# A change to a kernel

A Trainium2 kernel in raw Bass. Each change is traced through the code before it is run; then its result is given, and at the end why.

## The inputs

From the reference program:

~~~python
D_MODEL = 2048
BATCH = 1
SEQ = 128
DEPTH = 1
DEC_BATCH = 1
DEC_SEQ = 128
PAST_LEN = 128
GRID_W = 64
GLA_W = D_MODEL // 2
CONV_W = D_MODEL - GLA_W
GLA_HEADS = 4
DV_HEAD = GLA_W // GLA_HEADS
DK_HEAD = DV_HEAD // 2
GLA_DK = GLA_HEADS * DK_HEAD
GATE_RANK = 16
GATE_TAU = 16.0
CHUNK = 64
CONV_K = 31
N_EXPERTS = 16
N_GROUPS = 4
EXPERTS_PER_GROUP = N_EXPERTS // N_GROUPS
TOP_K = 2
MOE_FF = D_MODEL // 2
EXPERT_BLOCK = 128
DEEPNORM_ALPHA = (2 * DEPTH) ** 0.25
DEEPNORM_BETA = (8 * DEPTH) ** -0.25
EPS = 1e-5
V_START = 2 * GLA_DK
V_END = V_START + GLA_W
SPLIT_POINTS = (GLA_DK, 2 * GLA_DK, V_END, V_END + GLA_W, V_END + GLA_W + GATE_RANK, V_END + GLA_W + 2 * GATE_RANK)
IN_COLS = SPLIT_POINTS[-1] + 2 * CONV_W
kernel_name = 'hybrid_gla_conformer_moe_diffusion_step'
~~~

The reference program's inputs, by name, type and shape:

~~~text
x_prompt: float32 [1, 128, 2048]
x_sample: float32 [1, 128, 2048]
state_gla: float32 [1, 1, 2, 4, 128, 256]
c: float32 [1, 2048]
c_ctx: float32 [2048]
w_mod: float32 [1, 2048, 12288]
b_mod: float32 [1, 12288]
w_in: float32 [1, 2048, 5152]
w_gate_up: float32 [1, 2, 16, 512]
b_gate: float32 [1, 2, 512]
gla_norm_g: float32 [1, 1024]
w_dw: float32 [1, 31, 1024]
b_dw: float32 [1, 1024]
conv_ln_g: float32 [1, 1024]
conv_ln_b: float32 [1, 1024]
w_out: float32 [1, 2048, 2048]
ln1_g: float32 [1, 2048]
ln1_b: float32 [1, 2048]
ln2_g: float32 [1, 2048]
ln2_b: float32 [1, 2048]
w_router: float32 [2048, 16]
b_router: float32 [16]
w_e_gate: float32 [1, 16, 2048, 1024]
w_e_up: float32 [1, 16, 2048, 1024]
w_e_down: float32 [1, 16, 1024, 2048]
~~~

## The kernel

This version passes the check below. Parts that the changes do not touch are left out, as marked.

~~~python
from contextlib import ExitStack
import concourse.bass as bass
from concourse import mybir
ALU = mybir.AluOpType
ACT = mybir.ActivationFunctionType
F32 = mybir.dt.float32
I32 = mybir.dt.int32
U32 = mybir.dt.uint32
AX = mybir.AxisListType
P = 128
G = 2
D = 2048
KT = D // P
BANK = 512
NQ = D // BANK
HEADS, DK, DV = 4, 128, 256
HALF = 64
CAP = 128
BLK = 32
NBLK = CAP // BLK
GLA_W = CONV_W = 1024
CC = CONV_W // P
TAPS, PAD = 31, 15
RANK = 16
NE, NGRP, PER = 16, 4, 4
FF = 1024
FT = FF // P
EPS = 1e-5
ALPHA = 2.0 ** 0.25
TAU = 16.0
QSCALE = DK ** -0.5
SLOTS = 8
UNIT = 2048
SEG_UNITS = KT
PASS_UNITS = 8
PASSES_IN = 5
PASS_COL = (4128, 3104, 0, 1024, 2048)
Z_COL = 3072
GATE_BANKS = {1: (1, 2), 0: (2, 3)}
U_BANKS = (5, 6, 0, 5)
H2T_BANKS = (0, 1, 2, 7)
STEP_UNITS = 24
PRE_UNITS = 6 * SEG_UNITS + (PASSES_IN + 2) * PASS_UNITS
MAX_EXTRA = G * P * 2 // (CAP + 1)
NSTEP = NE + MAX_EXTRA
C_ID, C_INCF, C_RESTF, C_INCB, C_RESTB, C_BEFORE, C_ONES, C_IOTA, C_SEL = [P * i for i in range(9)]
C_SUM = C_SEL + 8 * P
C_KEY = C_SUM + 2
C_J = C_KEY + 32
C_EXP = C_J + 16 * MAX_EXTRA
C_OFF = C_EXP + NSTEP + 1
C_END = C_OFF + NSTEP + 1
def hybrid_step(nc, x_prompt, x_sample, state_gla, c, c_ctx, w_mod, b_mod, w_in, w_gate_up, b_gate,
# ... lines 54 to 56 left out
    with ExitStack() as ctx:
        def sb(name, shape, dt=F32):
            return ctx.enter_context(nc.sbuf_tensor(name, shape, dt))
        def sem(name):
            return ctx.enter_context(nc.semaphore(name))
        ps = [ctx.enter_context(nc.psum_tensor(f"bank{i}", [P, BANK], F32)) for i in range(8)]
        ring = sb("ring", [P, SLOTS, UNIT])
        xres = sb("xres", [P, G, D])
        hT = sb("hT", [P, KT, G * P])
        arena = sb("arena", [P, 5 * 2048])
        work = sb("work", [P, 10720])
        const = sb("const", [P, C_END])
        modrow = sb("modrow", [P, 4, BANK])
        lnrow = sb("lnrow", [P, 2, BANK])
        condT = sb("condT", [P, KT, 32])
        gcol = sb("gcol", [P, 3, CC])
# ... lines 73 to 78 left out
        small = sb("small", [P, 64])
        stats = sb("stats", [P, G, NQ, 6])
# ... lines 81 to 83 left out
        def part(t, at, *dims):
            n = 1
            for d in dims:
                n *= d
            v = t[:, at:at + n]
            if len(dims) == 2:
                return v.rearrange("p (a b) -> p a b", a=dims[0])
            if len(dims) == 3:
                return v.rearrange("p (a b c) -> p a b c", a=dims[0], b=dims[1])
            return v
        qk = part(arena, 0, G, 1024)
        vv = part(arena, 2048, G, 1024)
        rs = part(arena, 4096, G, 1024)
        uu = part(arena, 6144, G, 1024)
        convacc = part(arena, 6144, CC, G, P)
        gg = part(arena, 8192, G, 2, BANK)
        wz = part(arena, 0, KT, 32)
        zT = part(arena, 2048, 256)
        wgu = part(arena, 5120, 2, BANK)
        taprow = part(arena, 4096, 1024)
        posb = part(arena, 6144, D)
        rows = arena[0:88, 8192:8192 + P]
        h2 = part(arena, 0, G, D)
        acc = part(arena, 4096, G, D)
        g1b = part(arena, 4096, G, D)
# ... lines 109 to 119 left out
        UW = P + 2 * PAD
# ... lines 121 to 124 left out
        G2b = part(work, 0, G, D)
        B2b = part(work, 4096, G, D)
        XT = part(work, 0, KT, CAP)
# ... lines 128 to 135 left out
        ident = const[:, C_ID:C_ID + P]
        incl = [const[:, C_INCF:C_INCF + P], const[:, C_INCB:C_INCB + P]]
        rest = [const[:, C_RESTF:C_RESTF + P], const[:, C_RESTB:C_RESTB + P]]
        before = const[:, C_BEFORE:C_BEFORE + P]
        ones = const[:, C_ONES:C_ONES + P]
        iota = const[:, C_IOTA:C_IOTA + P]
        pick = lambda g, q: const[:, C_SEL + (2 * q + g) * P:C_SEL + (2 * q + g + 1) * P]
# ... lines 143 to 154 left out
            "xT_ps", "xT_evacuated", "modpart_evacuated", "modcol_ps", "bcol_ready", "modcol_ready",
            "h1_prompt", "h1_sample")]
        seg_out, seg_add, seg_dve = [sem(n) for n in ("seg_out", "seg_added", "seg_evacuated")]
        z_ps, z_ev, gate_ps, gate_out, gate_rdy = [sem(n) for n in (
            "z_ps", "z_evacuated", "gate_ps", "gate_out", "gate_ready")]
        ev = [sem(f"pass{i}_evacuated") for i in range(PASSES_IN)]
        uT_ps, uT_ev, conv_c, back_ps, back_var, back_ev = [sem(n) for n in (
            "uT_ps", "uT_evacuated", "conv_chain", "conv_back_ps", "conv_var", "conv_normed")]
        a_ps, a_exp, a_rdy, at_ps, at_ev, kv_ps, kv_ev, kv2_ps, o_ps, o_sq, o_rdy = [sem(n) for n in (
            "decays_ps", "decays_exp", "qk_decayed", "attn_ps", "attn_masked", "kv_ps", "state_mid", "kv2_ps",
            "o_ps", "o_rms", "o_ready")]
        fin_rdy, state_out = sem("final_state_ready"), sem("state_out")
        yT_ps, yT_ev, cT_ps, cT_ev = [sem(n) for n in ("yT_ps", "yT_evacuated", "cT_ps", "cT_evacuated")]
        bc_ps, bc_ev, row2 = [sem(n) for n in ("bcast_ps", "bcast_evacuated", "ln1_mod_rows")]
        m_ev, ln_v, ln_s, xn_rdy, h2_rdy, h2T_ps, h2T_v, h2T_s, lg_ps = [sem(n) for n in (
            "m_evacuated", "ln1_var", "ln1_sd", "x_normed", "h2_ready", "h2T_ps", "h2T_dve", "h2T_act", "logits_ps")]
        lmax, lexp, sel_rdy, rk_ps, tab_rdy = [sem(n) for n in (
            "logit_max", "logit_exp", "selected", "rank_ps", "steps_ready")]
        dch, ach = sem("dve_chain"), sem("act_chain")
        st_onehot, st_sel, st_gath, st_wTp, st_wN, st_wT, st_xv, st_xa = [sem(n) for n in (
# ... lines 175 to 183 left out
        def pass_bank(p, i):
            return (4 * p + i) % 7
        def pass_end(p):
            return 2 * SEG_UNITS + PASS_UNITS + 2 * PASS_UNITS * p - (1 if p else 0)
        def seg_slice(q):
            return slice(32 * q, 32 * q + 32)
        def for_steps(eng, expert, blocks):
            eng.wait_ge(tab_rdy, 1)
            with eng.Fori(0, NSTEP) as t:
                go = eng.value_load(steps[0:1, 3, bass.ds(t, 1)], min_val=0, max_val=1)
                with eng.If(go > 0):
                    nb = eng.value_load(steps[0:1, 1, bass.ds(t, 1)], min_val=1, max_val=NBLK)
                    b0 = eng.value_load(steps[0:1, 2, bass.ds(t, 1)], min_val=0, max_val=NBLK * NSTEP)
                    expert(t, b0)
                    for v in range(1, NBLK + 1):
                        with eng.If(nb == v):
                            blocks(t, b0, v)
# ... lines 201 to 204 left out
            def unit(dst, src):
                nonlocal n
                if n >= SLOTS:
                    sp.wait_ge(used, n - SLOTS + 1)
                sp.dma_start(dst, src).then_inc(slot[n % SLOTS], 16)
                n += 1
            def segment(s, kts=range(KT)):
                for kt in kts:
                    unit(ring[:, n % SLOTS, :], wmod2[kt * P:(kt + 1) * P, s * D:(s + 1) * D])
            def first_mod(qb):
                for s in range(2):
                    for u in range(4):
                        unit(ring[:, n % SLOTS, :].rearrange("p (i n) -> p i n", i=4),
                             wmod2[u * 512:(u + 1) * 512, s * D + qb * BANK:s * D + (qb + 1) * BANK]
                             .rearrange("(i p) n -> p i n", i=4))
            def wide_pass(w, col, us=range(PASS_UNITS), seg=None, kt0=0):
                for i, u in enumerate(us):
                    unit(ring[:, n % SLOTS, :].rearrange("p (i n) -> p i n", i=2),
                         w[u * 256:(u + 1) * 256, col:col + 1024].rearrange("(i p) n -> p i n", i=2))
                    if seg is not None:
                        segment(seg, [kt0 + i])
# ... lines 226 to 262 left out
            def gates(g):
                for d in range(2):
                    pool.wait_ge(gate_out, 4 * (1 - g) + 2 * d + 2)
                    nc.gpsimd.tensor_tensor(gg[:, g, d, :], gg[:, g, d, :], grelu[:, d, :], ALU.add).then_inc(gate_rdy, 1)
            def add_segment(s):
                pool.wait_ge(seg_out, s - 1)
                nc.gpsimd.tensor_tensor(modrow[:, s - 2, :], modrow[:, s - 2, :], segrow, ALU.add).then_inc(seg_add, 1)
# ... lines 270 to 286 left out
        def _(act):
            n = 0
            def link(ins):
                nonlocal n
                n += 1
                ins.then_inc(ach, 1)
                act.wait_ge(ach, n)
# ... lines 294 to 328 left out
            def evac(p, dst, func):
                act.wait_ge(used, pass_end(p))
                for g in range(G):
                    for hf in range(2):
                        nc.scalar.activation(dst[:, g, hf * BANK:(hf + 1) * BANK],
                                             ps[pass_bank(p, 2 * g + hf)][:, :], func).then_inc(ev[p], 1)
            evac(0, sig, ACT.Sigmoid)
            act.wait_ge(z_ps, 1)
            nc.scalar.copy(zT[0:32, :], ps[6][0:32, 0:256]).then_inc(z_ev, 1)
            def gates(g, banks):
                if g == 0:
                    act.wait_ge(gate_rdy, 2)
                for d in range(2):
                    dst = gg[:, g, d, :]
                    act.wait_ge(gate_ps, 2 * (1 - g) + d + 1)
                    nc.scalar.activation(grelu[:, d, :], ps[banks[d]][:, :], ACT.Relu, scale=-1.0).then_inc(gate_out, 1)
                    link(nc.scalar.activation(dst, ps[banks[d]][:, :], ACT.Abs))
                    link(nc.scalar.activation(dst, dst, ACT.Exp, scale=-1.0))
                    nc.scalar.activation(dst, dst, ACT.Ln, bias=ones[:, 0:1]).then_inc(gate_out, 1)
            def segment_out(s):
                act.wait_ge(used, pass_end(2 * s - 2) + 1)
                if s == 3:
                    act.wait_ge(seg_add, 1)
                nc.scalar.copy(segrow, ps[7][:, :]).then_inc(seg_out, 1)
            gates(1, GATE_BANKS[1])
            evac(2, qk, ACT.Copy)
            segment_out(2)
            gates(0, GATE_BANKS[0])
            evac(3, vv, ACT.Copy)
            evac(4, rs, ACT.Silu)
            segment_out(3)
            for gi, g in enumerate((1, 0)):
                if gi:
                    act.wait_ge(o_ps, 2)
                else:
                    act.wait_ge(gate_rdy, 4)
                    act.wait_ge(seg_add, 2)
                for d in range(2):
                    act.wait_ge(a_ps, 6 * gi + 1 + d)
                    nc.scalar.activation(qTt[:, d], ps[2 + d][:, :].rearrange("p (h t) -> p h t", h=HEADS),
                                         ACT.Exp).then_inc(a_exp, 1)
                    nc.scalar.activation(kTt[:, d], ps[2 + d][:, :].rearrange("p (h t) -> p h t", h=HEADS),
                                         ACT.Exp, scale=-1.0).then_inc(a_exp, 1)
                    act.wait_ge(a_ps, 6 * gi + 3 + d)
                    nc.scalar.activation(kdec[:, d, :], ps[4 + d][:, :], ACT.Exp).then_inc(a_exp, 1)
                if g == 0:
                    for i in range(4):
                        act.wait_ge(kv_ps, 4 + i + 1)
                        nc.scalar.copy(smid[:, i // 2, 2 * (i % 2):2 * (i % 2) + 2, :],
                                       ps[4 + i][:, :].rearrange("p (h v) -> p h v", h=2)).then_inc(kv_ev, 1)
                for h in range(HEADS):
                    act.wait_ge(o_ps, 2 * gi + h // 2 + 1)
                    link(nc.scalar.activation(junk[:, 0:DV], ps[2 + h // 2][:, (h % 2) * DV:(h % 2 + 1) * DV],
                                              ACT.Square, accum_out=small[:, 4 * g + h:4 * g + h + 1]))
                nc.scalar.activation(small[:, 16 + 4 * g:20 + 4 * g], small[:, 4 * g:4 * g + 4], ACT.Sqrt,
                                     bias=small[:, 63:64], scale=1.0 / DV).then_inc(o_sq, 1)
            act.wait_ge(fin_rdy, 8)
            act.dma_start(new_state[0, 0].rearrange("d h k v -> k d h v"), s0).then_inc(state_out, 16)
            act.wait_ge(back_var, 1)
            nc.scalar.activation(small[:, 32:34], small[:, 28:30], ACT.Sqrt, bias=small[:, 63:64]).then_inc(o_sq, 1)
            for i in range(G * CC):
                g, cc = divmod(i, CC)
                act.wait_ge(cT_ps, i // 4 + 1)
                nc.scalar.activation(hT[:, CC + cc, g * P:(g + 1) * P], ps[(6, 7, 0, 1)[i // 4]][:, (i % 4) * P:(i % 4 + 1) * P],
                                     ACT.Silu, bias=gcol[:, 2, cc:cc + 1], scale=gcol[:, 1, cc:cc + 1]).then_inc(cT_ev, 1)
            for i in range(24):
                dst = (g1b, G2b, B2b)[i // 8]
                g, q = divmod(i % 8, NQ)
                act.wait_ge(bc_ps, i + 1)
                if i == 8:
                    act.wait_ge(cT_ps, 4)
                    act.wait_ge(state_out, 16)
                nc.scalar.copy(dst[:, g, q * BANK:(q + 1) * BANK], ps[4 + i % 4][:, :]).then_inc(bc_ev, 1)
            for g in range(G):
                act.wait_ge(ln_v, g + 1)
                nc.scalar.activation(small[:, 40 + g:41 + g], small[:, 37 + 2 * g:38 + 2 * g], ACT.Sqrt,
                                     bias=small[:, 63:64]).then_inc(ln_s, 1)
                for b in range(2):
                    act.wait_ge(h2T_ps, 4 * g + 2 * b + 2)
# ... lines 408 to 413 left out
            for g in range(G):
                nc.scalar.activation(rt[:, 1, g * NE:(g + 1) * NE], rt[:, 0, g * NE:(g + 1) * NE], ACT.Exp,
                                     bias=small[:, 44 + g:45 + g], accum_out=small[:, 48 + g:49 + g]).then_inc(lexp, 1)
            def expert(t, b0):
                for i in (1, 3):
                    act.wait_ge(st_gath, t * 4 + (i + 1))
                    nc.scalar.copy(XT[:, 4 * i:4 * i + 4, :],
                                   ps[i][:, :].rearrange("p (k s) -> p k s", k=4)).then_inc(st_xa, 1)
                act.wait_ge(st_wTp, t + 1)
                nc.scalar.copy(wselN, ps[4][:, 0:256].rearrange("p (g t) -> p g t", g=G)).then_inc(st_wN, 1)
            def blocks(t, b0, v):
                act.wait_ge(used, t * STEP_UNITS + (PRE_UNITS + 16))
# ... lines 426 to 453 left out
        def _(pe):
# ... lines 455 to 457 left out
            def arrive():
                pe.wait_ge(slot[n % SLOTS], 16 * (n // SLOTS + 1))
# ... lines 460 to 467 left out
            def seg_units(bank, kts):
                nonlocal n
                for kt in kts:
                    arrive()
                    for q in range(NQ):
                        last = mm(ps[bank][seg_slice(q), :], condT[:, kt, :],
                                  ring[:, n % SLOTS, q * BANK:(q + 1) * BANK], start=(kt == 0), stop=(kt == KT - 1))
                    last.then_inc(used, 1)
                    n += 1
            def first_mod(qb):
                nonlocal n
                for s in range(2):
                    if qb:
                        pe.wait_ge(part_ev, 2 * qb - 1 + s)
                    for u in range(4):
                        arrive()
                        for i in range(4):
                            last = mm(ps[4 + s][seg_slice(i), :], condT[:, 4 * u + i, :],
                                      ring[:, n % SLOTS, i * BANK:(i + 1) * BANK], start=(u == 0), stop=(u == 3))
                        last.then_inc(used, 1)
                        n += 1
            def mod_columns(qb):
                if qb:
                    pe.wait_ge(col_rdy, qb)
                for s in range(2):
                    pe.wait_ge(part_ev, 2 * qb + s + 1)
                    for j in range(NQ):
                        c0 = 8 * s + 2 * j
                        last = mm(ps[6][:, c0:c0 + 2], modpart[:, s, j * P:(j + 1) * P], const[:, C_SUM:C_SUM + 2],
                                  start=True, stop=True)
                last.then_inc(col_ps, 1)
            def wide_pass(bank, us=range(PASS_UNITS), before=None, after=None):
                nonlocal n
                for u in us:
                    arrive()
                    for i in range(2):
                        kt = 2 * u + i
                        for k in range(4):
                            if before and kt == 0:
                                before(k)
                            g, hf = divmod(k, 2)
                            last = mm(ps[bank[k]][:, :], hT[:, kt, g * P:(g + 1) * P],
                                      ring[:, n % SLOTS, i * 1024 + hf * BANK:i * 1024 + (hf + 1) * BANK],
                                      start=(kt == 0), stop=(kt == KT - 1))
                    last.then_inc(used, 1)
                    n += 1
                    if after:
                        after(u)
# ... lines 516 to 545 left out
            def gates(g, banks):
                for d in range(2):
                    mm(ps[banks[d]][:, :], zT[:, g * P:(g + 1) * P], wgu[:, d, :], start=True, stop=True).then_inc(gate_ps, 1)
            def u_transposed():
                pe.wait_ge(ev[1], 4)
                for i in range(G * CC):
                    g, cc = divmod(i, CC)
                    b = i // 4
                    if i == 12:
                        pe.wait_ge(uT_ev, 1)
                    last = tr(ps[U_BANKS[b]][:, (i % 4) * P:(i % 4 + 1) * P], uu[:, g, cc * P:(cc + 1) * P], ident)
                    if i % 4 == 3:
                        last.then_inc(uT_ps, 1)
            for p in range(1, PASSES_IN):
                def free_bank(k):
# ... lines 561 to 564 left out
                    if p >= 2 and k == 0:
                        pe.wait_ge(ev[p - 2], 4)
                    if p == 2 and k == 0:
                        pe.wait_ge(gate_out, 4)
                    if p == 3 and k == 0:
                        pe.wait_ge(uT_ev, 4)
                    if p == 4 and k == 0:
                        pe.wait_ge(gate_out, 8)
                    if k == 3:
                        pe.wait_ge(ev[p - 1], 1)
                def after(u):
                    s = 2 + (p - 1) // 2
# ... lines 577 to 581 left out
                    if p == 1 and u == 2:
                        pe.wait_ge(ev[0], 4)
                        pe.wait_ge(z_ev, 1)
                        pe.wait_ge(s_wgu, 48)
                        gates(1, GATE_BANKS[1])
                    if p == 2 and u == 1:
                        u_transposed()
                    if p == 3 and u == 1:
                        pe.wait_ge(ev[2], 4)
                        gates(0, GATE_BANKS[0])
                wide_pass([pass_bank(p, i) for i in range(4)], before=free_bank, after=after)
            def half_segment(k):
                seg_units(0, range(4 * k, 4 * k + 4))
            def decays(gi, g):
                if gi == 0:
                    pe.wait_ge(gate_rdy, 4)
                    pe.wait_ge(ev[4], 4)
                    pe.wait_ge(seg_out, 2)
                else:
                    pe.wait_ge(o_rdy, 4)
                    pe.wait_ge(kv_ev, 8)
                for d in range(2):
                    for h in range(HEADS):
                        last = mm(ps[2 + d][:, h * P:(h + 1) * P], gg[:, g, d, h * P:(h + 1) * P], incl[d],
                                  start=True, stop=True)
                    last.then_inc(a_ps, 1)
                for d in range(2):
                    mm(ps[4 + d][:, :], rest[d], gg[:, g, d, :], start=True, stop=True).then_inc(a_ps, 1)
                for i in range(2):
                    for h in range(HEADS):
                        last = tr(ps[6 + i][:, h * P:(h + 1) * P], qk[:, g, i * 512 + h * P:i * 512 + (h + 1) * P], ident)
                    last.then_inc(a_ps, 1)
            def kv(g, chunk, signal):
                for d in range(2):
                    r = slice(HALF * chunk[d], HALF * chunk[d] + HALF)
                    for h in range(HEADS):
                        last = mm(ps[4 + 2 * d + h // 2][:, (h % 2) * DV:(h % 2 + 1) * DV],
                                  kdec[r, d, h * P:(h + 1) * P], vv[r, g, h * DV:(h + 1) * DV], start=True, stop=True)
                        if h % 2:
                            last.then_inc(signal, 1)
            def scores(gi, g):
                pe.wait_ge(a_rdy, 8 * (gi + 1))
                for d in range(2):
                    for h in range(HEADS):
                        last = mm(ps[2 + d][:, h * P:(h + 1) * P], kTt[:, d, h, :], qTt[:, d, h, :],
                                  start=True, stop=True)
                    last.then_inc(at_ps, 1)
                kv(g, (0, 1), kv_ps)
            def outputs(gi, g):
                pe.wait_ge(at_ev, 2 * (gi + 1))
                pe.wait_ge(kv_ev, 8 if gi == 0 else 12)
                if g == 1:
                    pe.wait_ge(s_s0, 16)
                for h in range(HEADS):
                    o = ps[2 + h // 2][:, (h % 2) * DV:(h % 2 + 1) * DV]
                    v = vv[:, g, h * DV:(h + 1) * DV]
                    mm(o, attnT[:, 0, h, :], v, start=True, stop=False)
                    parts = [(0, 1, smid), (1, 0, smid)]
                    if g == 1:
                        parts += [(0, 0, s0), (1, 1, s0)]
                    mm(o, attnT[:, 1, h, :], v, start=False, stop=False)
                    for i, (d, ch, st) in enumerate(parts):
                        r = slice(HALF * ch, HALF * ch + HALF)
                        last = mm(o[r, :], qTt[:, d, h, r], st[:, d, h, :], start=False,
                                  stop=(i >= len(parts) - 2))
                    if h % 2:
                        last.then_inc(o_ps, 1)
            pe.wait_ge(ev[3], 4)
            half_segment(0)
            decays(0, 1)
            half_segment(1)
            scores(0, 1)
            half_segment(2)
            outputs(0, 1)
            half_segment(3)
            decays(1, 0)
            scores(1, 0)
            pe.wait_ge(kv_ev, 12)
            kv(0, (1, 0), kv2_ps)
            outputs(1, 0)
            pe.wait_ge(fin_rdy, 8)
            pe.wait_ge(conv_c, TAPS * CC)
            for i in range(G * CC):
                g, cc = divmod(i, CC)
                last = tr(ps[4 + i // 4][:, (i % 4) * P:(i % 4 + 1) * P], convacc[:, cc, g, :], ident)
                if i % 4 == 3:
                    last.then_inc(back_ps, 1)
            pe.wait_ge(o_rdy, 8)
            pe.wait_ge(back_ev, 2)
            for i in range(G * 8):
                g, kt = divmod(i, 8)
                last = tr(ps[2 + i // 4][:, (i % 4) * P:(i % 4 + 1) * P], vv[:, g, kt * P:(kt + 1) * P], ident)
                if i % 4 == 3:
                    last.then_inc(yT_ps, 1)
            pe.wait_ge(seg_dve, 1)
            for i in range(G * CC):
                g, cc = divmod(i, CC)
                last = tr(ps[(6, 7, 0, 1)[i // 4]][:, (i % 4) * P:(i % 4 + 1) * P], uu[:, g, cc * P:(cc + 1) * P], ident)
                if i % 4 == 3:
                    last.then_inc(cT_ps, 1)
            def broadcast(i, row, g, q):
                if i >= 4:
                    pe.wait_ge(bc_ev, i - 3)
                mm(ps[4 + i % 4][:, :], pick(g, q), row, start=True, stop=True).then_inc(bc_ps, 1)
            pe.wait_ge(yT_ev, 4)
            pe.wait_ge(cT_ev, G * CC)
            pe.wait_ge(seg_add, 1)
            for i in range(8):
                broadcast(i, modrow[:, 0, :], i // 4, i % 4)
            wide_pass([0, 1, 2, 3])
            pe.wait_ge(row2, 1)
            for i in range(16):
                row = (modrow[:, 2, :], modrow[:, 1, :])[i // 8]
                broadcast(8 + i, row, i % 8 // 4, i % 4)
            pe.wait_ge(bc_ev, 24)
            wide_pass([4, 5, 6, 7])
            pe.wait_ge(m_ev, 4)
            seg_units(3, range(0, 8))
            for g in range(G):
                pe.wait_ge(h2_rdy, g + 1)
                for b in range(4):
# ... lines 703 to 727 left out
            def unit_in(t, i):
                pe.wait_ge(slot[i % SLOTS], t * 48 + 16 * (PRE_UNITS // SLOTS + i // SLOTS + 1))
# ... lines 730 to 746 left out
            def combine(t, b0):
                pe.wait_ge(bk_yf, b0 * 64 + 64)
                pe.wait_ge(st_wT, t + 1)
                for j in range(8):
                    g, q = divmod(j, 4)
                    if g:
                        pe.wait_ge(st_add, t * 8 + (q + 9))
                    mm(ps[q][:, :], wselT[:, g, :], yf[:, q * BANK:(q + 1) * BANK], start=True, stop=True).then_inc(st_cmb, 1)
# ... lines 755 to 792 left out
        def _(dve):
            n = 0
            v = nc.vector
            def link(ins):
                nonlocal n
                n += 1
                ins.then_inc(dch, 1)
                dve.wait_ge(dch, n)
# ... lines 801 to 812 left out
            def parts_out(qb):
                if qb:
                    dve.wait_ge(col_ps, qb)
                for s in range(2):
                    dve.wait_ge(used, (10 * qb - 2 if qb else 0) + 4 * (s + 1))
                    v.tensor_copy(modpart[:, s, :], ps[4 + s][:, :]).then_inc(part_ev, 1)
# ... lines 819 to 841 left out
            for i in range(4):
                g, hf = divmod(i, 2)
                dve.wait_ge(ev[0], i + 1)
                cs = slice(hf * BANK, (hf + 1) * BANK)
                v.tensor_tensor(uu[:, g, cs], ps[pass_bank(1, i)][:, :], sig[:, g, cs], ALU.mult).then_inc(ev[1], 1)
            for i in range(4):
                g = i // 2
                dve.wait_ge(uT_ps, i + 1)
                v.tensor_copy(uT[:, 4 * (i % 2):4 * (i % 2) + 4, g, PAD:PAD + P],
                              ps[U_BANKS[i]][:, :].rearrange("p (c t) -> p c t", c=4)).then_inc(uT_ev, 1)
            dve.wait_ge(uT_ev, 4)
            done = 0
            for c0 in range(0, CC, 2):
                for k in range(TAPS):
                    for cc in (c0, c0 + 1):
# ... lines 857 to 860 left out
                        else:
                            dve.wait_ge(conv_c, done - 1)
                            last = v.scalar_tensor_tensor(convacc[:, cc], src, tapT[:, cc, k:k + 1], convacc[:, cc],
                                                          ALU.mult, ALU.add)
                        last.then_inc(conv_c, 1)
                        done += 1
            def gla(gi, g):
                for d in range(2):
                    dve.wait_ge(a_exp, 6 * gi + 3 * d + 1)
                    cols = (63, 127) if d == 0 else (0, 64)
                    for ch in range(2):
                        link(v.tensor_copy(decay[:, d, ch, :], qTt[:, d, :, cols[ch]]))
                    dve.wait_ge(a_ps, 6 * gi + 5)
                    v.scalar_tensor_tensor(qTt[:, d], ps[6][:, :].rearrange("p (h t) -> p h t", h=HEADS), QSCALE,
                                           qTt[:, d], ALU.mult, ALU.mult).then_inc(a_rdy, 1)
                    dve.wait_ge(a_exp, 6 * gi + 3 * d + 2)
                    dve.wait_ge(a_ps, 6 * gi + 6)
                    v.tensor_tensor(kTt[:, d], ps[7][:, :].rearrange("p (h t) -> p h t", h=HEADS), kTt[:, d],
                                    ALU.mult).then_inc(a_rdy, 1)
                    dve.wait_ge(a_exp, 6 * gi + 3 * d + 3)
                    v.tensor_tensor(kdec[:, d, :], qk[:, g, 512:1024], kdec[:, d, :], ALU.mult).then_inc(a_rdy, 2)
                for d in range(2):
                    dve.wait_ge(at_ps, 2 * gi + d + 1)
                    v.copy_predicated(attnT[:, d], incl[d].bitcast(U32).unsqueeze(1).broadcast_to([P, HEADS, P]),
                                      ps[2 + d][:, :].rearrange("p (h t) -> p h t", h=HEADS)).then_inc(at_ev, 1)
                if g == 1:
                    dve.wait_ge(s_s0, 16)
                    for i in range(8):
                        d, h = divmod(i, HEADS)
                        dve.wait_ge(kv_ps, i // 2 + 1)
                        v.scalar_tensor_tensor(smid[:, d, h, :], s0[:, d, h, :], decay[:, d, d, h:h + 1],
                                               ps[4 + i // 2][:, (i % 2) * DV:(i % 2 + 1) * DV],
                                               ALU.mult, ALU.add).then_inc(kv_ev, 1)
                else:
                    dve.wait_ge(kv_ev, 12)
                    for i in range(8):
                        d, h = divmod(i, HEADS)
                        dve.wait_ge(kv2_ps, i // 2 + 1)
                        v.scalar_tensor_tensor(s0[:, d, h, :], smid[:, d, h, :], decay[:, d, 1 - d, h:h + 1],
                                               ps[4 + i // 2][:, (i % 2) * DV:(i % 2 + 1) * DV],
                                               ALU.mult, ALU.add).then_inc(fin_rdy, 1)
                dve.wait_ge(o_sq, gi + 1)
                link(v.reciprocal(small[:, 20 + 4 * g:24 + 4 * g], small[:, 16 + 4 * g:20 + 4 * g]))
                for h in range(HEADS):
                    v.scalar_tensor_tensor(vv[:, g, h * DV:(h + 1) * DV], ps[2 + h // 2][:, (h % 2) * DV:(h % 2 + 1) * DV],
                                           small[:, 20 + 4 * g + h:21 + 4 * g + h], rs[:, g, h * DV:(h + 1) * DV],
                                           ALU.mult, ALU.mult).then_inc(o_rdy, 1)
            def segment_in(s, bank, units):
                dve.wait_ge(used, units)
                v.tensor_tensor(modrow[:, s - 2, :], ps[bank][:, :], modrow[:, s - 2, :], ALU.add).then_inc(seg_dve, 1)
            dve.wait_ge(ev[4], 4)
            gla(0, 1)
            dve.wait_ge(s_bmod, 32)
            segment_in(4, 0, pass_end(4) + 1 + SEG_UNITS)
            gla(1, 0)
            for i in range(4):
                g, b = divmod(i, 2)
                dve.wait_ge(back_ps, i + 1)
                link(v.bn_stats(stats[:, g, b, :], ps[4 + i][:, :]))
            for g in range(G):
                link(v.bn_aggr(small[:, 50 + 2 * g:52 + 2 * g], stats[:, g, 0:2, :]))
            v.tensor_copy(small[:, 28:30], small[:, 51:54:2]).then_inc(back_var, 1)
            dve.wait_ge(o_sq, 3)
            link(v.reciprocal(small[:, 34:36], small[:, 32:34]))
            for g in range(G):
                for b in range(2):
                    last = v.tensor_scalar(uu[:, g, b * BANK:(b + 1) * BANK], ps[4 + 2 * g + b][:, :],
                                           small[:, 50 + 2 * g:51 + 2 * g], small[:, 34 + g:35 + g],
                                           ALU.subtract, ALU.mult)
                last.then_inc(back_ev, 1)
            for i in range(4):
                g, b = divmod(i, 2)
                dve.wait_ge(yT_ps, i + 1)
                v.tensor_tensor(hT[:, 4 * b:4 * b + 4, g * P:(g + 1) * P],
                                ps[2 + i][:, :].rearrange("p (k t) -> p k t", k=4),
                                gcol[:, 0, 4 * b:4 * b + 4].unsqueeze(2).broadcast_to([P, 4, P]), ALU.mult).then_inc(yT_ev, 1)
            dve.wait_ge(s_ln, 64)
            dve.wait_ge(seg_dve, 1)
            dve.wait_ge(seg_add, 2)
            link(v.scalar_tensor_tensor(lnrow[:, 1, :], modrow[:, 2, :], 1.0, lnrow[:, 1, :], ALU.add, ALU.mult))
            link(v.scalar_tensor_tensor(modrow[:, 2, :], modrow[:, 2, :], 1.0, lnrow[:, 0, :], ALU.add, ALU.mult))
            v.tensor_tensor(modrow[:, 1, :], modrow[:, 1, :], lnrow[:, 1, :], ALU.add).then_inc(row2, 1)
            dve.wait_ge(bc_ev, 8)
            for p in range(2):
                dve.wait_ge(used, PRE_UNITS - SEG_UNITS + (p - 1) * PASS_UNITS)
                for g in range(G):
                    for hf in range(2):
                        q = 2 * p + hf
                        cs = slice(q * BANK, (q + 1) * BANK)
# ... lines 950 to 952 left out
                        link(v.scalar_tensor_tensor(xres[:, g, cs], xres[:, g, cs], ALPHA, g1b[:, g, cs], ALU.mult, ALU.add))
                        v.bn_stats(stats[:, g, q, :], xres[:, g, cs]).then_inc(dch, 1)
                        n += 1
            dve.wait_ge(dch, n)
            for g in range(G):
                v.bn_aggr(small[:, 36 + 2 * g:38 + 2 * g], stats[:, g, :, :]).then_inc(ln_v, 1)
            for g in range(G):
                dve.wait_ge(ln_s, g + 1)
                link(v.reciprocal(small[:, 42 + g:43 + g], small[:, 40 + g:41 + g]))
                if g == 0:
                    dve.wait_ge(bc_ev, 24)
                link(v.scalar_tensor_tensor(h2[:, g, :], xres[:, g, :], small[:, 36 + 2 * g:37 + 2 * g],
                                            G2b[:, g, :], ALU.subtract, ALU.mult))
                v.scalar_tensor_tensor(h2[:, g, :], h2[:, g, :], small[:, 42 + g:43 + g], B2b[:, g, :],
                                       ALU.mult, ALU.add).then_inc(h2_rdy, 1)
                for b in range(2):
                    dve.wait_ge(h2T_ps, 4 * g + 2 * b + 1)
                    v.tensor_copy(hT[:, 8 * b:8 * b + 4, g * P:(g + 1) * P],
                                  ps[H2T_BANKS[2 * b]][:, :].rearrange("p (k t) -> p k t", k=4)).then_inc(h2T_v, 1)
            for g in range(G):
                v.tensor_scalar(xres[:, g, :], xres[:, g, :], small[:, 36 + 2 * g:37 + 2 * g],
                                small[:, 42 + g:43 + g], ALU.subtract, ALU.mult).then_inc(xn_rdy, 1)
            v.memset(acc, 0.0).then_inc(st_add, 8)
            v.memset(wselT, 0.0).then_inc(st_wT, 1)
# ... lines 977 to 995 left out
            def best(src, mx, key, hot):
                link(v.tensor_reduce(mx, src, AX.X, ALU.max))
                link(v.tensor_tensor(key, src, b4(mx), ALU.is_equal))
                link(v.tensor_tensor(key, key, key4[:, 0:4 * mx.shape[1]].rearrange("p (a b) -> p a b", b=PER), ALU.mult))
                link(v.tensor_reduce(f8(3)[:, 0:mx.shape[1]], key, AX.X, ALU.max))
                link(v.tensor_tensor(hot, key, b4(f8(3)[:, 0:mx.shape[1]]), ALU.is_equal))
# ... lines 1002 to 1025 left out
            def block_count(dst, src, base):
                link(v.tensor_scalar(dst, src, base + BLK + 0.5, 1.0, ALU.is_gt, ALU.add))
                for k in range(2, NBLK):
                    link(v.scalar_tensor_tensor(dst, src, base + k * BLK + 0.5, dst, ALU.is_gt, ALU.add))
            def prefix(a, b, width):
                sh = 1
                while sh < width:
                    link(v.tensor_copy(rt[:, b, 0:sh], rt[:, a, 0:sh]))
                    link(v.tensor_tensor(rt[:, b, sh:width], rt[:, a, sh:width], rt[:, a, 0:width - sh], ALU.add))
                    a, b, sh = b, a, 2 * sh
                return a
# ... lines 1037 to 1064 left out
            def select(t, e):
                for g in range(G):
                    v.tensor_scalar(sel[:, g, :], iota, const[:, bass.ds(t + C_OFF, 1)],
                                    rt[:, 7, bass.ds(e + g * NE, 1)], ALU.add, ALU.is_equal).then_inc(st_onehot, 1)
                dve.wait_ge(st_onehot, t * 2 + 2)
                for g in range(G):
                    last = v.tensor_scalar(wsel[:, g, :], sel[:, g, :], rt[:, 5, bass.ds(e + g * NE, 1)], None, ALU.mult)
                last.then_inc(st_sel, 1)
            def expert(t, b0):
                for i in (0, 2):
                    dve.wait_ge(st_gath, t * 4 + (i + 1))
                    v.tensor_copy(XT[:, 4 * i:4 * i + 4, :],
                                  ps[i][:, :].rearrange("p (k s) -> p k s", k=4)).then_inc(st_xv, 1)
                dve.wait_ge(st_wTp, t + 1)
                nxt = dve.value_load(steps[0:1, 0, bass.ds(t + 1, 1)], min_val=0, max_val=NE - 1)
                select(t + 1, nxt)
            def blocks(t, b0, nb):
                for b in range(nb):
                    dve.wait_ge(bk_hs, b0 + (b + 1))
                    if b >= 2:
                        dve.wait_ge(bk_hTp, b0 + (b - 1))
                    v.tensor_tensor(hh[:, b % 2, :], hs[:, b % 2, :], ps[b][:, 256:512], ALU.mult).then_inc(bk_h, 1)
                    if b >= 1:
                        hT_out(b0, b - 1)
                hT_out(b0, nb - 1)
                add(t)
            def add(t):
                for j in range(8):
                    g, q = divmod(j, 4)
                    cs = slice(q * BANK, (q + 1) * BANK)
                    dve.wait_ge(st_cmb, t * 8 + (j + 1))
                    v.tensor_tensor(acc[:, g, cs], ps[q][:, :], acc[:, g, cs], ALU.add).then_inc(st_add, 1)
            def hT_out(b0, b):
                dve.wait_ge(bk_hTp, b0 + (b + 1))
                v.tensor_copy(hTm[:, b], ps[4 + b][:, 0:256].rearrange("p (j t) -> p j t", j=2)).then_inc(bk_hT, 1)
# ... lines 1100 to 1120 left out
_INS = ['x_prompt', 'x_sample', 'state_gla', 'c', 'c_ctx', 'w_mod', 'b_mod', 'w_in', 'w_gate_up', 'b_gate',
        'gla_norm_g', 'w_dw', 'b_dw', 'conv_ln_g', 'conv_ln_b', 'w_out', 'ln1_g', 'ln1_b', 'ln2_g', 'ln2_b',
        'w_router', 'b_router', 'w_e_gate', 'w_e_up', 'w_e_down']
_OUTS = [((1, 128, 2048), 'float32'), ((1, 128, 2048), 'float32'), ((1, 1, 2, 4, 128, 256), 'float32')]
def _constants():
# ... lines 1126 to 1141 left out
    t[:, C_KEY:C_KEY + 32] = np.tile([4, 3, 2, 1], 8)
# ... lines 1143 to 1152 left out
def kernel(**inputs):
# ... lines 1154 to 1160 left out
    for name, a in [(n, inputs[n]) for n in _INS] + [("table", table), ("pos", pos)]:
        a = _np.ascontiguousarray(a)
        arrays[f"in_{name}_dram"] = a
        args.append(nc.dram_tensor(f"in_{name}_dram", a.shape, _mybir.dt.from_np(a.dtype), kind="ExternalInput").ap())
    for i, (shape, dtype) in enumerate(_OUTS):
        dt = _mybir.dt.from_np(_np.dtype(dtype))
        args.append(nc.dram_tensor(f"out_{i}_dram", shape, dt, kind="ExternalOutput").ap())
# ... lines 1168 to 1171 left out
~~~

## The check

Each version is built for the chip and then run in the instruction-level simulator with its race detector on. The run must end, and the outputs must be finite and agree with the reference within bounds. A version can fail by a data race, a semaphore race, a deadlock, NaN or inf, wrong values, a read of memory that it has not written, or a refusal by the build. The simulator fills memory that was never written with NaN and refuses most reads of bytes that still belong to an earlier tile.

## Change 1, to the kernel above

~~~diff
--- before.py
+++ after.py
@@ -38,6 +38,7 @@
 Z_COL = 3072
 GATE_BANKS = {1: (1, 2), 0: (2, 3)}
 U_BANKS = (5, 6, 0, 5)
+BACK_BANKS = ((6, 0), (1, 6))
 H2T_BANKS = (0, 1, 2, 7)
 STEP_UNITS = 24
 PRE_UNITS = 6 * SEG_UNITS + (PASSES_IN + 2) * PASS_UNITS
@@ -96,6 +97,7 @@
         rs = part(arena, 4096, G, 1024)
         uu = part(arena, 6144, G, 1024)
         convacc = part(arena, 6144, CC, G, P)
+        cn = part(work, 4096, G, 1024)
         gg = part(arena, 8192, G, 2, BANK)
         wz = part(arena, 0, KT, 32)
         zT = part(arena, 2048, 256)
@@ -158,14 +160,14 @@
         z_ps, z_ev, gate_ps, gate_out, gate_rdy = [sem(n) for n in (
             "z_ps", "z_evacuated", "gate_ps", "gate_out", "gate_ready")]
         ev = [sem(f"pass{i}_evacuated") for i in range(PASSES_IN)]
-        uT_ps, uT_ev, conv_c, back_ps, back_var, back_ev = [sem(n) for n in (
-            "uT_ps", "uT_evacuated", "conv_chain", "conv_back_ps", "conv_var", "conv_normed")]
+        uT_ps, uT_ev, conv_c, back_ps, back_var, back_sd, back_ev = [sem(n) for n in (
+            "uT_ps", "uT_evacuated", "conv_chain", "conv_back_ps", "conv_var", "conv_sd", "conv_normed")]
         a_ps, a_exp, a_rdy, at_ps, at_ev, kv_ps, kv_ev, kv2_ps, o_ps, o_sq, o_rdy = [sem(n) for n in (
             "decays_ps", "decays_exp", "qk_decayed", "attn_ps", "attn_masked", "kv_ps", "state_mid", "kv2_ps",
             "o_ps", "o_rms", "o_ready")]
         fin_rdy, state_out = sem("final_state_ready"), sem("state_out")
         yT_ps, yT_ev, cT_ps, cT_ev = [sem(n) for n in ("yT_ps", "yT_evacuated", "cT_ps", "cT_evacuated")]
-        bc_ps, bc_ev, row2 = [sem(n) for n in ("bcast_ps", "bcast_evacuated", "ln1_mod_rows")]
+        bc_in, row2 = [sem(n) for n in ("rows_broadcast", "ln1_mod_rows")]
         m_ev, ln_v, ln_s, xn_rdy, h2_rdy, h2T_ps, h2T_v, h2T_s, lg_ps = [sem(n) for n in (
             "m_evacuated", "ln1_var", "ln1_sd", "x_normed", "h2_ready", "h2T_ps", "h2T_dve", "h2T_act", "logits_ps")]
         lmax, lexp, sel_rdy, rk_ps, tab_rdy = [sem(n) for n in (
@@ -355,6 +357,10 @@
             segment_out(2)
             gates(0, GATE_BANKS[0])
             evac(3, vv, ACT.Copy)
+            for g in range(G):
+                act.wait_ge(back_var, g + 1)
+                nc.scalar.activation(small[:, 32 + g:33 + g], small[:, 51 + 2 * g:52 + 2 * g], ACT.Sqrt,
+                                     bias=small[:, 63:64]).then_inc(back_sd, 1)
             evac(4, rs, ACT.Silu)
             segment_out(3)
             for gi, g in enumerate((1, 0)):
@@ -371,6 +377,12 @@
                                          ACT.Exp, scale=-1.0).then_inc(a_exp, 1)
                     act.wait_ge(a_ps, 6 * gi + 3 + d)
                     nc.scalar.activation(kdec[:, d, :], ps[4 + d][:, :], ACT.Exp).then_inc(a_exp, 1)
+                if g == 1:
+                    for i in range(G * CC):
+                        cg, cc = divmod(i, CC)
+                        act.wait_ge(cT_ps, i // 4 + 1)
+                        nc.scalar.activation(hT[:, CC + cc, cg * P:(cg + 1) * P], ps[1][:, (i % 4) * P:(i % 4 + 1) * P],
+                                             ACT.Silu, bias=gcol[:, 2, cc:cc + 1], scale=gcol[:, 1, cc:cc + 1]).then_inc(cT_ev, 1)
                 if g == 0:
                     for i in range(4):
                         act.wait_ge(kv_ps, 4 + i + 1)
@@ -384,21 +396,20 @@
                                      bias=small[:, 63:64], scale=1.0 / DV).then_inc(o_sq, 1)
             act.wait_ge(fin_rdy, 8)
             act.dma_start(new_state[0, 0].rearrange("d h k v -> k d h v"), s0).then_inc(state_out, 16)
-            act.wait_ge(back_var, 1)
-            nc.scalar.activation(small[:, 32:34], small[:, 28:30], ACT.Sqrt, bias=small[:, 63:64]).then_inc(o_sq, 1)
-            for i in range(G * CC):
-                g, cc = divmod(i, CC)
-                act.wait_ge(cT_ps, i // 4 + 1)
-                nc.scalar.activation(hT[:, CC + cc, g * P:(g + 1) * P], ps[(6, 7, 0, 1)[i // 4]][:, (i % 4) * P:(i % 4 + 1) * P],
-                                     ACT.Silu, bias=gcol[:, 2, cc:cc + 1], scale=gcol[:, 1, cc:cc + 1]).then_inc(cT_ev, 1)
-            for i in range(24):
-                dst = (g1b, G2b, B2b)[i // 8]
-                g, q = divmod(i % 8, NQ)
-                act.wait_ge(bc_ps, i + 1)
-                if i == 8:
-                    act.wait_ge(cT_ps, 4)
-                    act.wait_ge(state_out, 16)
-                nc.scalar.copy(dst[:, g, q * BANK:(q + 1) * BANK], ps[4 + i % 4][:, :]).then_inc(bc_ev, 1)
+            def broadcast(dst, place):
+                for g in range(G):
+                    for q in range(NQ):
+                        r = 32 * q + g
+                        act.dma_start(dst[:, g, q * BANK:(q + 1) * BANK],
+                                      modrow[r:r + 1, place, :].unsqueeze(1).broadcast_to([1, P, BANK])).then_inc(bc_in, 16)
+            act.wait_ge(o_rdy, 8)
+            act.wait_ge(cT_ps, 4)
+            act.wait_ge(seg_add, 1)
+            broadcast(g1b, 0)
+            act.wait_ge(row2, 1)
+            act.wait_ge(state_out, 16)
+            broadcast(G2b, 2)
+            broadcast(B2b, 1)
             for g in range(G):
                 act.wait_ge(ln_v, g + 1)
                 nc.scalar.activation(small[:, 40 + g:41 + g], small[:, 37 + 2 * g:38 + 2 * g], ACT.Sqrt,
@@ -586,6 +597,16 @@
                         gates(1, GATE_BANKS[1])
                     if p == 2 and u == 1:
                         u_transposed()
+                    if p == 4 and u in (1, 4):
+                        g = (u - 1) // 3
+                        if g == 0:
+                            pe.wait_ge(ev[3], 4)
+                            pe.wait_ge(conv_c, TAPS * CC)
+                        else:
+                            pe.wait_ge(back_ev, 1)
+                        for cc in range(CC):
+                            last = tr(ps[BACK_BANKS[g][cc // 4]][:, (cc % 4) * P:(cc % 4 + 1) * P], convacc[:, cc, g, :], ident)
+                        last.then_inc(back_ps, 1)
                     if p == 3 and u == 1:
                         pe.wait_ge(ev[2], 4)
                         gates(0, GATE_BANKS[0])
@@ -646,11 +667,23 @@
                                   stop=(i >= len(parts) - 2))
                     if h % 2:
                         last.then_inc(o_ps, 1)
-            pe.wait_ge(ev[3], 4)
+            def conv_transposed(i):
+                g = i // 2
+                if i:
+                    pe.wait_ge(cT_ev, 4 * i)
+                for k in range(4):
+                    cc = 4 * (i % 2) + k
+                    last = tr(ps[1][:, k * P:(k + 1) * P], cn[:, g, cc * P:(cc + 1) * P], ident)
+                last.then_inc(cT_ps, 1)
+            pe.wait_ge(back_ev, 2)
+            decays(0, 1)
+            conv_transposed(0)
             half_segment(0)
-            decays(0, 1)
+            conv_transposed(1)
             half_segment(1)
+            conv_transposed(2)
             scores(0, 1)
+            conv_transposed(3)
             half_segment(2)
             outputs(0, 1)
             half_segment(3)
@@ -659,41 +692,15 @@
             pe.wait_ge(kv_ev, 12)
             kv(0, (1, 0), kv2_ps)
             outputs(1, 0)
+            pe.wait_ge(o_rdy, 8)
             pe.wait_ge(fin_rdy, 8)
-            pe.wait_ge(conv_c, TAPS * CC)
-            for i in range(G * CC):
-                g, cc = divmod(i, CC)
-                last = tr(ps[4 + i // 4][:, (i % 4) * P:(i % 4 + 1) * P], convacc[:, cc, g, :], ident)
-                if i % 4 == 3:
-                    last.then_inc(back_ps, 1)
-            pe.wait_ge(o_rdy, 8)
-            pe.wait_ge(back_ev, 2)
             for i in range(G * 8):
                 g, kt = divmod(i, 8)
                 last = tr(ps[2 + i // 4][:, (i % 4) * P:(i % 4 + 1) * P], vv[:, g, kt * P:(kt + 1) * P], ident)
                 if i % 4 == 3:
                     last.then_inc(yT_ps, 1)
-            pe.wait_ge(seg_dve, 1)
-            for i in range(G * CC):
-                g, cc = divmod(i, CC)
-                last = tr(ps[(6, 7, 0, 1)[i // 4]][:, (i % 4) * P:(i % 4 + 1) * P], uu[:, g, cc * P:(cc + 1) * P], ident)
-                if i % 4 == 3:
-                    last.then_inc(cT_ps, 1)
-            def broadcast(i, row, g, q):
-                if i >= 4:
-                    pe.wait_ge(bc_ev, i - 3)
-                mm(ps[4 + i % 4][:, :], pick(g, q), row, start=True, stop=True).then_inc(bc_ps, 1)
             pe.wait_ge(yT_ev, 4)
-            pe.wait_ge(cT_ev, G * CC)
-            pe.wait_ge(seg_add, 1)
-            for i in range(8):
-                broadcast(i, modrow[:, 0, :], i // 4, i % 4)
             wide_pass([0, 1, 2, 3])
-            pe.wait_ge(row2, 1)
-            for i in range(16):
-                row = (modrow[:, 2, :], modrow[:, 1, :])[i // 8]
-                broadcast(8 + i, row, i % 8 // 4, i % 4)
-            pe.wait_ge(bc_ev, 24)
             wide_pass([4, 5, 6, 7])
             pe.wait_ge(m_ev, 4)
             seg_units(3, range(0, 8))
@@ -864,6 +871,18 @@
                                                           ALU.mult, ALU.add)
                         last.then_inc(conv_c, 1)
                         done += 1
+            for g in range(G):
+                dve.wait_ge(back_ps, g + 1)
+                for b in range(2):
+                    link(v.bn_stats(stats[:, g, b, :], ps[BACK_BANKS[g][b]][:, :]))
+                v.bn_aggr(small[:, 50 + 2 * g:52 + 2 * g], stats[:, g, 0:2, :]).then_inc(back_var, 1)
+                dve.wait_ge(back_sd, g + 1)
+                link(v.reciprocal(small[:, 34 + g:35 + g], small[:, 32 + g:33 + g]))
+                for b in range(2):
+                    last = v.tensor_scalar(cn[:, g, b * BANK:(b + 1) * BANK], ps[BACK_BANKS[g][b]][:, :],
+                                           small[:, 50 + 2 * g:51 + 2 * g], small[:, 34 + g:35 + g],
+                                           ALU.subtract, ALU.mult)
+                last.then_inc(back_ev, 1)
             def gla(gi, g):
                 for d in range(2):
                     dve.wait_ge(a_exp, 6 * gi + 3 * d + 1)
@@ -885,6 +904,7 @@
                                       ps[2 + d][:, :].rearrange("p (h t) -> p h t", h=HEADS)).then_inc(at_ev, 1)
                 if g == 1:
                     dve.wait_ge(s_s0, 16)
+                    dve.wait_ge(cT_ps, 4)
                     for i in range(8):
                         d, h = divmod(i, HEADS)
                         dve.wait_ge(kv_ps, i // 2 + 1)
@@ -915,21 +935,6 @@
             gla(1, 0)
             for i in range(4):
                 g, b = divmod(i, 2)
-                dve.wait_ge(back_ps, i + 1)
-                link(v.bn_stats(stats[:, g, b, :], ps[4 + i][:, :]))
-            for g in range(G):
-                link(v.bn_aggr(small[:, 50 + 2 * g:52 + 2 * g], stats[:, g, 0:2, :]))
-            v.tensor_copy(small[:, 28:30], small[:, 51:54:2]).then_inc(back_var, 1)
-            dve.wait_ge(o_sq, 3)
-            link(v.reciprocal(small[:, 34:36], small[:, 32:34]))
-            for g in range(G):
-                for b in range(2):
-                    last = v.tensor_scalar(uu[:, g, b * BANK:(b + 1) * BANK], ps[4 + 2 * g + b][:, :],
-                                           small[:, 50 + 2 * g:51 + 2 * g], small[:, 34 + g:35 + g],
-                                           ALU.subtract, ALU.mult)
-                last.then_inc(back_ev, 1)
-            for i in range(4):
-                g, b = divmod(i, 2)
                 dve.wait_ge(yT_ps, i + 1)
                 v.tensor_tensor(hT[:, 4 * b:4 * b + 4, g * P:(g + 1) * P],
                                 ps[2 + i][:, :].rearrange("p (k t) -> p k t", k=4),
@@ -940,7 +945,7 @@
             link(v.scalar_tensor_tensor(lnrow[:, 1, :], modrow[:, 2, :], 1.0, lnrow[:, 1, :], ALU.add, ALU.mult))
             link(v.scalar_tensor_tensor(modrow[:, 2, :], modrow[:, 2, :], 1.0, lnrow[:, 0, :], ALU.add, ALU.mult))
             v.tensor_tensor(modrow[:, 1, :], modrow[:, 1, :], lnrow[:, 1, :], ALU.add).then_inc(row2, 1)
-            dve.wait_ge(bc_ev, 8)
+            dve.wait_ge(bc_in, 128)
             for p in range(2):
                 dve.wait_ge(used, PRE_UNITS - SEG_UNITS + (p - 1) * PASS_UNITS)
                 for g in range(G):
@@ -960,7 +965,7 @@
                 dve.wait_ge(ln_s, g + 1)
                 link(v.reciprocal(small[:, 42 + g:43 + g], small[:, 40 + g:41 + g]))
                 if g == 0:
-                    dve.wait_ge(bc_ev, 24)
+                    dve.wait_ge(bc_in, 384)
                 link(v.scalar_tensor_tensor(h2[:, g, :], xres[:, g, :], small[:, 36 + 2 * g:37 + 2 * g],
                                             G2b[:, g, :], ALU.subtract, ALU.mult))
                 v.scalar_tensor_tensor(h2[:, g, :], h2[:, g, :], small[:, 42 + g:43 + g], B2b[:, g, :],
~~~

### Trace

1. The hunks in order.
- `BACK_BANKS = ((6, 0), (1, 6))`: banks for the convolution's return transposes.
- `cn` at `work` 4096..6144; the normalised convolution moves there from `uu`.
- Semaphores: `back_sd` and `bc_in` added, `bc_ps` and `bc_ev` dropped.
- Act: two Sqrt into `small` 32, 33 between `evac(3)` and `evac(4)`; the 16 Silu activations move into the first GLA trip and read bank 1; 24 PSUM copies become 24 DMAs from `modrow` into `g1b`, `G2b`, `B2b`.
- PE: return transposes inside pass 4 at units 1 and 4; `conv_transposed` on bank 1; old transposes and `broadcast` removed, with waits on `seg_dve`, `cT_ev`, `seg_add`, `row2`, `bc_ev`.
- DVE: statistics and normalisation right after the convolution; `cT_ps` 4 before `smid`; `bc_in` 128 and 384 replace `bc_ev` 8 and 24.

2. Banks in pass 4. `(4 * p + i) % 7` gives 5, 6, 0, 1 for pass 3 and 2, 3, 4, 5 for pass 4; segments 2 and 3 use bank 7. Group 0 goes to 6 and 0 after `pe.wait_ge(ev[3], 4)`. Group 1 goes to 1 and 6 after `back_ev` 1, posted by the last normalise of group 0, the last reader of 6. Disjoint from 2 to 5 and 7, so clean.

3. Can pass 4 lock up? PE at unit 1 needs `conv_c` 248, which DVE produces without any further PE event. `back_ps` 1 leads to `back_var` 1, Act's Sqrt, `back_sd` 1, then `back_ev` 1, and PE passes unit 4; the same again for group 1. Act stands before `evac(4)` meanwhile, but no wait printed for the rest of pass 4 needs `ev[4]`; `gate_out` 8 and `ev[3]` come earlier on Act. `free_bank` and `after` are partly left out. No cycle is visible.

4. Statistics operands. `bn_aggr` writes 50..51 for g = 0 and 52..53 for g = 1; Sqrt reads 51 and 53 into 32 and 33; the reciprocal writes 34 and 35 under `link`. The normalise reads the mean in 50, ordered through `back_var`, Act, `back_sd`. Every DVE read-after-write has a semaphore, as the Trainium skill's VectorE page asks of same-engine dependences. `small[:, 63:64]` is written on an unprinted line, so nothing is concluded from that.

5. Does `cn` meet live bytes? The placement of `smid`, `s0`, `sig` and `grelu` is in lines left out. The new `dve.wait_ge(cT_ps, 4)` before the `smid` writes suggests `smid` shares these bytes; after four groups PE has finished reading `cn`. `B2b` covers 4096..8192 and is issued after `o_rdy` 8, beyond that point. The printed lines show no conflict.

6. First GLA trip. PE waits `back_ev` 2, so banks 0, 1 and 6 are free. `decays` uses 2 to 7, `half_segment` 0, `conv_transposed` 1. Group i waits `cT_ev` 4i: 4, 8, 12, all four readers of the previous contents. Act reaches its Silu loop after the exponentials, which need only `gate_rdy` 4, `seg_add` 2 and `a_ps` 1 to 4. DVE's `cT_ps` 4 depends on `cT_ev` 12, from Act, whose Silu loop waits there for PE's `cT_ps` 1 to 3, and on PE passing `scores(0, 1)`, whose `a_rdy` 8 DVE posts before that wait; PE's `outputs` waits for `kv_ev` 8 only after issuing group 3. No cycle. Ring order is unchanged, since the transposes consume no units.

7. The Silu writes `hT` 8..15, which passes 0 to 4 read. `cT_ps` 1 comes from a PE instruction after them, and the skill's TensorE page says matmuls complete in program order. The opposite direction: `pe.wait_ge(cT_ev, G * CC)` is gone before the output pass. PE now waits `o_rdy` 8; its DVE producer waits `o_sq`, posted by Act after all 16 Silu on a FIFO queue. Closed.

8. The removed `pe.wait_ge(seg_dve, 1)` protected bank 0. DVE's `segment_in(4, ...)` precedes `gla(1, 0)`, whose last increments make `o_rdy` 8, awaited by PE before it overwrites bank 0. Closed by `pe.wait_ge(o_rdy, 8)`. Banks 4 to 7 for the second output pass are covered by `fin_rdy` 8 and `yT_ev` 4.

9. Destinations of the DMAs. `g1b` lies on `arena` 4096..8192, over `rs` and `uu`/`convacc`. `o_rdy` 8 closes the `rs` reads; `cT_ps` 4 follows PE's `convacc` transposes. `G2b` and `B2b` wait additionally for `state_out` 16, so `s0` is out. Source rows 32q + g agree with `seg_slice(q)`; the table behind `pick` is in `_constants`, left out. The source has one partition and a zero step in a later dim, which repeats a source legally.

10. Counts on `bc_in`. One `broadcast` call issues 2 × 4 = 8 DMAs of 16, so 128; three calls give 384. Every one of the 24 increments the same semaphore. DVE waits 128 before it reads `g1b`. Can only the first eight DMAs meet that? Act issues `g1b`'s eight, then `act.wait_ge(row2, 1)` and `act.wait_ge(state_out, 16)`, then issues `G2b`. It never waits for `bc_in` itself.

11. Does `row2` hold `G2b` behind the wait? DVE posts `row2` on the `modrow[:, 1, :]` add, and the next line is `dve.wait_ge(bc_in, 128)`. So `row2` is posted before the wait is passed, without regard to `g1b`. `state_out` concerns another transfer. Hence `G2b`'s DMAs can be in flight together with `g1b`'s eight. For example, seven `g1b` transfers (112) and one `G2b` transfer (16) make 128 with the eighth `g1b` slice still landing.

12. Does the shared Act queue order them? The Trainium skill's DMA page says no: completion is not FIFO per issuing engine, and two DMAs in flight on one semaphore let a wait pass before the first has landed. After the wait DVE reads `g1b[:, g, cs]`, so the bytes are unordered too. The final wait for 384 takes every increment and is sound. The printed passing waits `s_wgu` 48 and `s_bmod` 32 on shared DMA semaphores show no such staged count, and each `slot` semaphore holds one transfer at a time.

13. Weighing. Bank reuse, deadlock and `hT` ordering close. The defect is the staged wait `bc_in` 128, which increments of the `G2b` and `B2b` DMAs can also meet; this follows from program structure rather than timing. The data race on `g1b` is its consequence, so the semaphore fault should be named first. Residual doubt: a checker that treats one engine's DMAs as completing in order would accept it. The forecast is a semaphore race.

Verdict before the run: it fails with a semaphore race (chance of passing: 17 in 100).

### Result

The version failed with a semaphore race.

~~~text
SemaphoreRace: DVE (I-5455) waits for semaphore $174 rows_broadcast >= 128, which can be met by Activation (I-909) (incremented it to 16), Activation (I-910) (incremented it to 32), Activation (I-911) (incremented it to 48), Activation (I-912) (incremented it to 64), Activation (I-913) (incremented it to 80), Activation (I-914) (incremented it to 96), Activation (I-915) (incremented it to 112), Activation (I-916) (incremented it to 128) and also by Activation (I-912) (incremented it to 64), Activation (I-913) (incremented it to 80), Activation (I-914) (incremented it to 96), Activation (I-915) (incremented it to 112), Activation (I-916) (incremented it to 128), Activation (I-919) (incremented it to 144), Activation (I-920) (incremented it to 160), Activation (I-921) (incremented it to 176): on hardware the wait may pass after either.
~~~

## Trying a fix

Steps 10 to 12 found it. DVE's wait on `rows_broadcast >= 128` counts the eight `g1b` DMAs, I-909 to I-916, but the message's second set takes I-919 and I-920, issued without waiting for them, in place of I-909 to I-911. `G2b` and `B2b` need a count of their own.

~~~diff
--- before.py
+++ after.py
@@ -168,5 +168,5 @@
         fin_rdy, state_out = sem("final_state_ready"), sem("state_out")
         yT_ps, yT_ev, cT_ps, cT_ev = [sem(n) for n in ("yT_ps", "yT_evacuated", "cT_ps", "cT_evacuated")]
-        bc_in, row2 = [sem(n) for n in ("rows_broadcast", "ln1_mod_rows")]
+        bc_in, ln_in, row2 = [sem(n) for n in ("rows_broadcast", "ln_rows_broadcast", "ln1_mod_rows")]
         m_ev, ln_v, ln_s, xn_rdy, h2_rdy, h2T_ps, h2T_v, h2T_s, lg_ps = [sem(n) for n in (
             "m_evacuated", "ln1_var", "ln1_sd", "x_normed", "h2_ready", "h2T_ps", "h2T_dve", "h2T_act", "logits_ps")]
@@ -397,18 +397,18 @@
             act.wait_ge(fin_rdy, 8)
             act.dma_start(new_state[0, 0].rearrange("d h k v -> k d h v"), s0).then_inc(state_out, 16)
-            def broadcast(dst, place):
+            def broadcast(dst, place, landed):
                 for g in range(G):
                     for q in range(NQ):
                         r = 32 * q + g
                         act.dma_start(dst[:, g, q * BANK:(q + 1) * BANK],
-                                      modrow[r:r + 1, place, :].unsqueeze(1).broadcast_to([1, P, BANK])).then_inc(bc_in, 16)
+                                      modrow[r:r + 1, place, :].unsqueeze(1).broadcast_to([1, P, BANK])).then_inc(landed, 16)
             act.wait_ge(o_rdy, 8)
             act.wait_ge(cT_ps, 4)
             act.wait_ge(seg_add, 1)
-            broadcast(g1b, 0)
+            broadcast(g1b, 0, bc_in)
             act.wait_ge(row2, 1)
             act.wait_ge(state_out, 16)
-            broadcast(G2b, 2)
-            broadcast(B2b, 1)
+            broadcast(G2b, 2, ln_in)
+            broadcast(B2b, 1, ln_in)
             for g in range(G):
                 act.wait_ge(ln_v, g + 1)
@@ -966,5 +966,5 @@
                 link(v.reciprocal(small[:, 42 + g:43 + g], small[:, 40 + g:41 + g]))
                 if g == 0:
-                    dve.wait_ge(bc_in, 384)
+                    dve.wait_ge(ln_in, 256)
                 link(v.scalar_tensor_tensor(h2[:, g, :], xres[:, g, :], small[:, 36 + 2 * g:37 + 2 * g],
                                             G2b[:, g, :], ALU.subtract, ALU.mult))
~~~

`bc_in` then has eight increments of 16 in all, so 128 needs every `g1b` transfer; `ln_in` has sixteen, so 256 needs all of `G2b` and `B2b`. Neither total can be met by a substitute, and no new wait can close a cycle. The kernel takes one more semaphore. The larger risk is a fault hidden behind this one, such as an overlap of `cn` with bytes placed on left-out lines. Chance of passing: 84 in 100.

The patched version passed the check.

The pass confirms that the race on `rows_broadcast` is gone; the patched version was not run on a chip. The patch cures the fault and gives up no overlap, since it adds no wait, only one semaphore. The cause's "takes I-919 and I-920" is one short: the message's second set also has I-921, so three DMAs replace I-909 to I-911. The feared overlap of `cn` did not show. The printed lines show no other place to mend.

## Why change 1 failed

The rule that decides the case is in the Trainium skill's DMA page: completion is not FIFO per issuing engine, and DMAs in flight on one semaphore can fill each other's count. Before the change, `bc_ev` 8 counted copies by Act, one increment each from an in-order queue, so only the first eight could meet it.

On hardware the result could be wrong: DVE could read `g1b` slices that have not landed (not run).

The trace in hindsight. The trace's forecast was right, and steps 10 to 12 decided it. Step 11's seven-plus-one mix is another valid set; the message prints five plus three.

One detail in step 2 is false: `back_ev` 1 is posted by the normalise with b = 1, which reads bank 0 (`BACK_BANKS[0]` is `(6, 0)`). The last reader of bank 6 is the normalise just before it on DVE's in-order queue, so the conclusion stands. Recounted: 31 × 8 = 248, 8 × 16 = 128, 24 × 16 = 384, and 16 × 16 = 256 for the patched version's second wait.

The result settles step 13's doubt about a checker that treats one engine's DMAs as completing in order: for these DMAs on `bc_in` this one does not. The consequent read of unlanded `g1b` bytes is absent from the patched version.

Step 5 inferred the overlap of `smid` with `cn` from an added wait, since the placement is left out. Steps 3 and 4 also met unprinted lines, namely parts of `free_bank` and `after` and the write of `small[:, 63:64]`; step 4 concluded nothing from its own.

To carry over. When copies become DMAs that share one semaphore, check every wait below the final total: unless the later DMAs are ordered after that wait, or after the increments that it counts, their increments can meet it. A count that was sound for in-order engine increments need not be sound for DMA increments.
